# A change to a kernel

A Trainium2 kernel in Tile. Each change is traced through the code before it is run; then its result is given, and at the end why.

## The inputs

From the reference program:

~~~python
D_MODEL = 1024
BATCH = 1
SEQ = 512
DEPTH = 2
GRID_W = 64
CTX_LEN = 256
Q_BLOCK = 128
ROPE_THETA = 10000.0
EPS = 1e-6
N_MOD = 6
N_BRANCH = 3
CONV_DIM = 512
CONV_WIDTH = 31
MLA_HEADS = 8
MLA_Q_RANK = 384
MLA_KV_RANK = 256
MLA_NOPE = 64
MLA_ROPE = 32
MLA_V = 64
MLA_QK = MLA_NOPE + MLA_ROPE
GQA_HEADS = 8
GQA_KV_HEADS = 2
GQA_HEAD_DIM = 64
GQA_GROUP = GQA_HEADS // GQA_KV_HEADS
D_FF = 2816
FFN_CONV_WIDTH = 3
MLA_SCALE = MLA_QK ** -0.5
GQA_SCALE = GQA_HEAD_DIM ** -0.5
SECTION_WIDTHS = (2 * CONV_DIM, MLA_Q_RANK, MLA_KV_RANK, MLA_ROPE,
                  GQA_HEADS * GQA_HEAD_DIM, GQA_KV_HEADS * GQA_HEAD_DIM, GQA_KV_HEADS * GQA_HEAD_DIM,
                  N_BRANCH * D_MODEL)
IN_COLS = 2 * CONV_DIM + MLA_Q_RANK + MLA_KV_RANK + MLA_ROPE + (GQA_HEADS + 2 * GQA_KV_HEADS) * GQA_HEAD_DIM + N_BRANCH * D_MODEL
kernel_name = 'hybrid_conv_mla_gqa_dit_trunk'
~~~

The reference program's inputs, by name, type and shape:

~~~text
x: float32 [1, 512, 1024]
c: float32 [1, 1024]
ctx: float32 [1, 256, 1024]
c_ctx: float32 [1024]
w_mod: float32 [2, 1024, 6144]
b_mod: float32 [2, 6144]
g_norm1: float32 [2, 1024]
g_norm2: float32 [2, 1024]
w_in: float32 [2, 1024, 5536]
b_gate: float32 [2, 3072]
conv_dw_w: float32 [2, 31, 512]
conv_dw_b: float32 [2, 512]
conv_ln_g: float32 [2, 512]
conv_ln_b: float32 [2, 512]
w_conv_out: float32 [2, 512, 1024]
g_q_a: float32 [2, 384]
w_q_b: float32 [2, 384, 768]
g_kv_a: float32 [2, 256]
w_kv_b: float32 [2, 256, 1024]
g_mla_q: float32 [2, 96]
g_mla_k: float32 [2, 96]
w_mla_o: float32 [2, 512, 1024]
g_gqa_q: float32 [2, 64]
g_gqa_k: float32 [2, 64]
w_gqa_o: float32 [2, 512, 1024]
w_out: float32 [2, 1024, 1024]
w_up: float32 [2, 1024, 5632]
ffn_dw_w: float32 [2, 3, 5632]
ffn_dw_b: float32 [2, 5632]
w_down: float32 [2, 2816, 1024]
~~~

## The kernel

This version passes the check below. Parts that the changes do not touch are left out, as marked.

~~~python
from collections import deque
from contextlib import ExitStack
import concourse.bass as bass
import concourse.tile as tile
from concourse import mybir
from concourse._compat import with_exitstack
F32 = mybir.dt.float32
F32R = mybir.dt.float32r
I32 = mybir.dt.int32
AF = mybir.ActivationFunctionType
ALU = mybir.AluOpType
AX = mybir.AxisListType
L, D, NX, NCTX = 2, 1024, 512, 256
T = NX + NCTX
KD = D // 128
CW, CD = 31, 512
NH = 8
QK, NOPE, ROPE = 96, 64, 32
DFF = 2816
KF = DFF // 128
GROUPS = [6, 6, 5, 5]
EPS = 1e-6
MLA_SCALE = QK ** -0.5
GQA_SCALE = NOPE ** -0.5
RAW_BUFS, SPLIT_BUFS, BIG_BUFS, HALF_BUFS = 4, 4, 42, 11
LAG = 4
DVE_HI, DVE_LO = (0,), (5,)
V_BMOD, V_GN1, V_GN2, V_BG = 0, 48, 56, 64
V_CW, V_CB, V_LG, V_LB = 88, 212, 216, 220
V_GQA, V_GKVA, V_FW, V_FB, V_N = 224, 227, 229, 361, 405
G_MQ, G_MK, G_GQ, G_GK = 0, 96, 192, 256
XS, CS = (0, NX, 0), (NX, NCTX, 1)
XA, XB = (0, NX // 2, 0), (NX // 2, NX // 2, 0)
class Step:
    def __init__(self, blocks, fn, budget):
        self.blocks, self.fn, self.budget = blocks, fn, budget
class Feeder:
    def __init__(self, blocks, load, split):
        self.blocks, self.load, self.split = blocks, load, split
        self.n_load = self.n_split = self.n_take = self.n_done = 0
        self.raw, self.ready = {}, {}
        self.hold = 0
    def feed(self):
        moved = True
        while moved:
# ... lines 46 to 50 left out
            if self.n_split < self.n_load:
                if not self.blocks[self.n_split][2]:
                    self.n_split += 1
                    moved = True
# ... lines 55 to 58 left out
    def take(self, n):
        self.feed()
        r = []
        for i in range(self.n_take, self.n_take + n):
            r.append(self.ready[i] if self.blocks[i][2] else self.raw[i])
        self.n_take += n
        return r
    def release(self):
        if self.n_done < self.n_take:
            i = self.n_done
            (self.ready if self.blocks[i][2] else self.raw).pop(i)
            self.n_done += 1
            self.feed()
@with_exitstack
def trunk_kernel(ctx: ExitStack, tc: tile.TileContext, x_t, ctx_t, cc, vec, grow, ident, rope,
# ... lines 74 to 76 left out
    def nm(s):
        uid[0] += 1
        return f"{s}_{uid[0]}"
    const = ctx.enter_context(tc.tile_pool(name="const", bufs=1))
    rawp = ctx.enter_context(tc.tile_pool(name="rawp", bufs=RAW_BUFS))
    hip = ctx.enter_context(tc.tile_pool(name="hip", bufs=SPLIT_BUFS))
    lop = ctx.enter_context(tc.tile_pool(name="lop", bufs=SPLIT_BUFS))
    bigp = ctx.enter_context(tc.tile_pool(name="bigp", bufs=BIG_BUFS))
    pp = ctx.enter_context(tc.tile_pool(name="pp", bufs=HALF_BUFS))
    smp = ctx.enter_context(tc.tile_pool(name="smp", bufs=12))
    psp = ctx.enter_context(tc.tile_pool(name="psp", bufs=8, space=bass.MemoryType.PSUM))
    drp = ctx.enter_context(tc.tile_pool(name="drp", bufs=1, space=bass.MemoryType.DRAM))
    ctx.enter_context(tc.manual_schedule())
    def big(s, dt=F32):
        return bigp.tile([128, T], dt, tag="big", name=nm(s))
    def half(s, dt=F32):
        return pp.tile([128, 512], dt, tag="half", name=nm(s))
    def small(s):
        return smp.tile([128, 48], F32, tag="sm", name=nm(s))
    def psum(s):
        return psp.tile([128, 512], F32, tag="ps", name=nm(s))
    def dram(s, shape, dt=F32):
        return drp.tile(shape, dt, name=nm(s))
# ... lines 100 to 102 left out
    V, P = nc.vector, nc.gpsimd
    def cpA(o, i, scale=1.0):
        act(out=o, in_=i, func=AF.Copy, scale=scale)
    def cpV(o, i):
        V.tensor_copy(out=o, in_=i)
    def tt(e, o, a, b, op):
        e.tensor_tensor(out=o, in0=a, in1=b, op=op)
    def stt(o, a, s, b, op0, op1):
        V.scalar_tensor_tensor(out=o, in0=a, scalar=s, in1=b, op0=op0, op1=op1)
    def f(ap):
        return ap.bitcast(F32)
    def warm(func):
        act(out=small("warm")[:, 0:1], in_=ones[:, 0:1], func=func)
    idn = const.tile([128, 128], F32, name="idn")
    ones = const.tile([128, 128], F32, name="ones")
    cs = const.tile([128, KD, 32], F32, name="cs")
    vct = const.tile([128, V_N], F32, name="vct")
    vm = [const.tile([128, V_BG], F32, name=f"vm{l}") for l in range(L)]
    gg = const.tile([128, 320], F32, name="gg")
    mods = [const.tile([128, 48, 2], F32, name=f"mods{l}") for l in range(L)]
    am = [[const.tile([128, KD, 2], F32, name=f"am{l}{i}") for i in range(2)] for l in range(L)]
    mxs = [const.tile([128, 128], F32, name=f"mxs{i}") for i in range(2)]
    kr = const.tile([128, 6, ROPE], F32, name="kr")
    cct = const.tile([128, KD, 2], F32, name="cct")
# ... lines 127 to 133 left out
    def add(blocks, fn, budget=(0, 0)):
        steps.append(Step(blocks, fn, budget))
    def W(ap, n):
        return (ap, n, True)
    def R(ap, n):
        return (ap, n, False)
    def wload(blk):
        ap, n, _ = blk
        r = rawp.tile([128, 1024], F32, tag="raw", name=nm("raw"))
        dma(r[:, 0:n], ap)
        return r
    def wsplit(blk, r):
        n = blk[1]
        hi = hip.tile([128, 1024], F32R, tag="hi", name=nm("hi"))
        lo = lop.tile([128, 1024], F32R, tag="lo", name=nm("lo"))
        cpA(hi[:, 0:n], r[:, 0:n])
        tt(V, lo[:, 0:n], r[:, 0:n], f(hi[:, 0:n]), ALU.subtract)
        return hi, lo
    feeder = Feeder([], wload, wsplit)
    bgq, cvq = deque(), deque()
    def pump(bv, bp):
        while bgq and bv > 0:
            x = bgq.popleft()
            if x is None:
                break
            x[1]()
            bv -= x[0]
        while cvq and bp > 0:
            c, fn = cvq.popleft()
            fn()
            bp -= c
    def gemm(pss, wts, acts, kts=None):
        n = len(wts)
        for k in (range(n) if kts is None else kts):
            (wh, wl), (ah, al) = wts[k], acts[k]
            for j, (w, a) in enumerate(((wh, ah), (wh, al), (wl, ah))):
                for p, (c0, cn, _) in pss:
                    mm(p[:, 0:cn], lhsT=w, rhs=a[:, c0:c0 + cn],
                       start=(k == 0 and j == 0), stop=(k == n - 1 and j == 2))
    def ktiles(b, k0, n, m=128):
        hi, lo = b
        return [(hi[:, (k0 + k) * m:(k0 + k + 1) * m], lo[:, (k0 + k) * m:(k0 + k + 1) * m]) for k in range(n)]
    def rsqrt_parts(z, n):
        def start():
            v = z["v"]
            y, z["t"], h = small("rsy"), small("rst"), small("rsh")
            z["y"], z["h"] = y, h
            V.tensor_scalar(y[:, :n].bitcast(I32), v[:, :n].bitcast(I32), 1, None, op0=ALU.logical_shift_right)
            V.tensor_scalar(y[:, :n].bitcast(I32), y[:, :n].bitcast(I32), -1.0, float(0x5F3759DF),
                            op0=ALU.mult, op1=ALU.add)
            V.tensor_scalar(h[:, :n], v[:, :n], -0.5, None, op0=ALU.mult)
        def newton():
            y, t, h = z["y"], z["t"], z["h"]
            tt(V, t[:, :n], y[:, :n], y[:, :n], ALU.mult)
            tt(V, t[:, :n], t[:, :n], h[:, :n], ALU.mult)
            stt(y[:, :n], t[:, :n], 1.5, y[:, :n], ALU.add, ALU.mult)
        return [(0.6, start)] + [(0.8, newton)] * 3
    def rsqrt(v, n):
        z = {"v": v}
        for _, p in rsqrt_parts(z, n):
            p()
        return z["y"]
    def colsum(acc, t0, nt):
        p = psum("cs")
        for t in range(nt):
            mm(p[:, t:t + 1], lhsT=acc[:, (t0 + t) * 128:(t0 + t + 1) * 128], rhs=ones[:, 0:1], start=True, stop=True)
        return p
    def rstd(p, nt, d):
        v = small("rsv")
        V.tensor_scalar(v[:, :nt], p[:, :nt], 1.0 / d, EPS, op0=ALU.mult, op1=ALU.add)
        return rsqrt(v, nt)
    def bcast(o, r, t0, nt):
        for s0 in range(0, nt, 4):
            p = psum("bc")
            n = min(4, nt - s0)
            for t in range(n):
                mm(p[:, t * 128:(t + 1) * 128], lhsT=r[:, s0 + t:s0 + t + 1].to_broadcast([128, 128]),
                   rhs=idn[:], start=True, stop=True)
            cpA(o[:, (t0 + s0) * 128:(t0 + s0 + n) * 128], p[:, 0:n * 128])
    class SumSq:
        def __init__(self):
            self.acc, self.seen = big("ssq"), set()
        def add(self, srcs):
            fresh = [s for s in srcs if s[1] not in self.seen]
            rest = [s for s in srcs if s[1] in self.seen]
            for s, c0, n in fresh:
                act(out=self.acc[:, c0:c0 + n], in_=s, func=AF.Square)
                self.seen.add(c0)
            if rest:
                sq = big("sq")
                for s, c0, n in rest:
                    act(out=sq[:, c0:c0 + n], in_=s, func=AF.Square)
                    tt(V, self.acc[:, c0:c0 + n], self.acc[:, c0:c0 + n], sq[:, c0:c0 + n], ALU.add)
    class Norm:
        def __init__(self, l, which, X, chunks):
            self.l, self.which, self.X, self.chunks = l, which, X, chunks
            self.ss, self.r, self.rb, self.H = SumSq(), {}, None, None
        def square(self, k, cis):
            self.ss.add([(self.X[k][:, c0:c0 + n], c0, n) for c0, n, _ in (self.chunks[i] for i in cis)])
        def sums(self, ci):
            c0, n, _ = self.chunks[ci]
            self.r[ci] = rstd(colsum(self.ss.acc, c0 // 128, n // 128), n // 128, D)
        def spread(self, ci):
            c0, n, _ = self.chunks[ci]
            if self.rb is None:
                self.rb = big("rb")
            bcast(self.rb, self.r[ci], c0 // 128, n // 128)
# ... lines 241 to 260 left out
    def first_quad(b, norm, tiles, done):
        H = norm.H
        ws = [ktiles(x, 0, KD) for x in b]
        late = len(norm.chunks) > 1 and 1 not in norm.r
        for ci, ch in enumerate(norm.chunks):
            ps = [[(p, s) for p, s in t if s == ch] for t in tiles]
# ... lines 267 to 324 left out
    def bg_step(n=1):
        for _ in range(n):
            if bg:
                mod_step(*bg.pop(0))
    st = {}
# ... lines 330 to 349 left out
    def setup_sq(_):
        for k in range(KD):
            st["n1"].square(k, [0, 1])
    def setup_norm(_):
        for ci in range(2):
            st["n1"].sums(ci)
    def setup_norm2(_):
        for ci in range(2):
            st["n1"].spread(ci)
    def layer(l):
# ... lines 360 to 367 left out
        def vcol(o):
            return vv[:, o:o + 1]
        def gain_load(_):
            if l > 0:
                dma(vct[:], vec[l])
            else:
                st["n1"].apply(0)
                st["n1"].apply(1)
        add([], gain_load)
        def late_loads(_):
            dma(gg[:], grow[l:l + 1, :].to_broadcast([128, 320]))
            tt(V, gg[:, G_MQ:G_MQ + NOPE], gg[:, G_MQ:G_MQ + NOPE], gg[:, G_MK:G_MK + NOPE], ALU.mult)
            st["rp"] = big("rp")
            dma(st["rp"][:], rope)
            if l == 0:
                dma(vm[1][:], vec[1, :, 0:V_BG])
        def glu_g(j, pg):
            sg = big("sg")
            for p, s in pg:
                act(out=sg[:, s[0]:s[0] + s[1]], in_=p[:, 0:s[1]], func=AF.Sigmoid)
            st["sg"] = sg
# ... lines 389 to 397 left out
                def fn():
                    d = i - CW // 2
                    w = vcol(V_CW + j * CW + i)
                    tmp = big("ct") if onpool else None
                    for s in qseg:
                        a0, a1 = s[0] + max(0, -d), s[0] + s[1] - max(0, d)
                        if tmp is None:
                            stt(acc[:, a0:a1], y[:, a0 + d:a1 + d], w, acc[:, a0:a1], ALU.mult, ALU.add)
                        else:
                            cpA(tmp[:, a0:a1], y[:, a0 + d:a1 + d], w)
                            tt(P, acc[:, a0:a1], acc[:, a0:a1], tmp[:, a0:a1], ALU.add)
# ... lines 409 to 412 left out
        def glu0(b):
            n1 = st["n1"]
            tiles = [[(psum("gl"), s) for s in qseg] for _ in range(4)]
            def done(i):
                (glu_a if i % 2 else glu_g)(i // 2, tiles[i])
            first_quad(b, n1, tiles, done)
            st["H"] = n1.H
            st.pop("n1")
            st.pop("X")
        add([W(w_a[l, i], 1024) for i in range(4)], glu0)
        for j in range(2, 4):
            def gfn(b, j=j):
                pg = [(psum("gg"), s) for s in qseg]
                gemm(pg, ktiles(b[0], 0, KD), st["H"])
                glu_g(j, pg)
            def afn(b, j=j):
                pa = [(psum("ga"), s) for s in qseg]
                gemm(pa, ktiles(b[0], 0, KD), st["H"])
                glu_a(j, pa)
# ... lines 432 to 454 left out
        def tok(wsrc, nb, kper, ncols, nt, evac, pre=None, tb=None):
            acc = {}
            for bi in range(nb):
                def fn(b, bi=bi):
                    H = st["H"]
# ... lines 460 to 477 left out
        def lat_rstd():
            st["rqa"] = rstd(colsum(st.pop("qass").acc, 0, nq), nq, 384)
            st["rkva"] = rstd(colsum(st.pop("kvass").acc, 0, 6), 6, 256)
        def kkv_evac(t, p):
            if t == 0:
                st["gt"] = [big("gt") for _ in range(6)]
            c = cpV if t == 5 else cpA
            c(kr[:, t, :], p[:, 0:32])
            c(st["gt"][t][:, 512:768], p[:, 32:288])
        def gq_evac(t, p):
            (cpA if t % 2 else cpV)(st["gt"][t][:, 0:512], p[:])
# ... lines 489 to 491 left out
        def rope_kr():
            rp = st["rp"].rearrange("p (t c) -> p t c", c=192)
            q4, tmp = ROPE // 4, half("rt")
            tv = tmp[:, 0:4 * ROPE].rearrange("p (t a b e) -> p t a b e", t=4, a=2, b=2)
            v = kr[:, 0:4, :]
            v5 = v.rearrange("p t (a b e) -> p t a b e", a=2, b=2)
            s5 = rp[:, :, ROPE:2 * ROPE].rearrange("p t (a b e) -> p t a b e", a=2, b=2)
            for a in range(2):
                for bb in range(2):
                    tt(P, tv[:, :, a, bb, :], v5[:, :, a, 1 - bb, :], s5[:, :, a, bb, :], ALU.mult)
            tt(P, v, v, rp[:, :, 0:ROPE], ALU.mult)
            tt(P, v, v, tmp[:, 0:4 * ROPE].rearrange("p (t e) -> p t e", t=4), ALU.add)
# ... lines 504 to 518 left out
        def head_ss(view, nh, hd, dst):
            sq = half("hs") if nh * hd <= 512 else big("hs")
            sv = sq[:, 0:nh * hd].rearrange("p (h e) -> p h e", h=nh)
            act(out=sv, in_=view, func=AF.Square)
            V.tensor_reduce(out=dst, in_=sv, axis=AX.X, op=ALU.add)
        def qproj(b):
            qa = st["qa"]
            Q = [big("qm") for _ in range(nq)]
# ... lines 527 to 544 left out
            def a(t):
                def fn():
                    if t == 0:
                        ss[0] = small("qss")
                    head_ss(st["Q"][t].rearrange("p (h e) -> p h e", h=8), 8, QK, ss[0][:, t * 8:t * 8 + 8])
                return fn
            def b():
                r3 = small("rqb")
                cpV(r3[:, 0:n].rearrange("p (t h) -> p t h", h=8),
                    st["rqa"][:, 0:nq].unsqueeze(2).to_broadcast([128, nq, 8]))
                v = small("qv")
                tt(V, v[:, :n], ss[0][:, :n], r3[:, :n], ALU.mult)
                tt(V, v[:, :n], v[:, :n], r3[:, :n], ALU.mult)
                V.tensor_scalar(v[:, :n], v[:, :n], 1.0 / QK, EPS, op0=ALU.mult, op1=ALU.add)
                y[0] = rsqrt(v, n)
                tt(V, y[0][:, :n], y[0][:, :n], r3[:, :n], ALU.mult)
            def c(t):
                def fn():
                    qv = st["Q"][t].rearrange("p (h e) -> p h e", h=8)
                    for h in range(8):
                        stt(qv[:, h, :], qv[:, h, :], y[0][:, t * 8 + h:t * 8 + h + 1], gg[:, G_MQ:G_MQ + QK],
                            ALU.mult, ALU.mult)
                    if t < 4:
                        rope_tok(V, qv[:, :, NOPE:QK], 8, ROPE, t, 0)
                return fn
# ... lines 570 to 577 left out
                def view(t, c0=c0, nh=nh):
                    return st["gt"][t][:, c0:c0 + nh * 64].rearrange("p (h e) -> p h e", h=nh)
                def a(t, nh=nh, ss=ss, view=view):
                    def fn():
                        if t == 0:
                            ss[0] = small("gss")
                        head_ss(view(t), nh, 64, ss[0][:, t * nh:(t + 1) * nh])
                    return fn
                def b(n=n, ss=ss, y=y):
                    v = small("gv")
                    V.tensor_scalar(v[:, :n], ss[0][:, :n], 1.0 / 64, EPS, op0=ALU.mult, op1=ALU.add)
                    y[0] = rsqrt(v, n)
                def c(t, nh=nh, g0=g0, y=y, view=view):
                    def fn():
                        qv = view(t)
                        for h in range(nh):
                            stt(qv[:, h, :], qv[:, h, :], y[0][:, t * nh + h:t * nh + h + 1], gg[:, g0:g0 + 64],
                                ALU.mult, ALU.mult)
                        if t < 4:
                            rope_tok(V, qv, nh, 64, t, 64)
                    return fn
# ... lines 599 to 620 left out
            def a():
                t0, t1 = big("la"), big("lb")
                tt(V, t0[:, :nT], acc[0][:, :nT], acc[3][:, :nT], ALU.add)
                tt(V, t1[:, :nT], acc[1][:, :nT], acc[2][:, :nT], ALU.add)
                tt(V, t0[:, :nT], t0[:, :nT], t1[:, :nT], ALU.add)
                z["s"] = t0
            def b():
                z["pm"] = [(psum("mu"), s) for s in qseg]
                for p, s in z["pm"]:
                    mm(p[:, 0:s[1]], lhsT=ones[:], rhs=z["s"][:, s[0]:s[0] + s[1]], start=True, stop=True)
                z["ss"] = SumSq()
            def c(j):
                def fn():
                    for p, s in z["pm"]:
                        cc_ = slice(s[0], s[0] + s[1])
                        stt(acc[j][:, cc_], p[:, 0:s[1]], -1.0 / CD, acc[j][:, cc_], ALU.mult, ALU.add)
                    z["ss"].add([(acc[j][:, s[0]:s[0] + s[1]], s[0], s[1]) for s in qseg])
                return fn
            def d():
                z["r"] = rstd(colsum(z["ss"].acc, 0, nq), nq, CD)
            def e():
                z["rb"] = big("lrb")
                bcast(z["rb"], z["r"], 0, nq)
            def g(j):
                def fn():
                    a_, sg = acc[j], [half("lsg") for _ in qseg]
                    hi, lo = big("ch", F32R), big("cl", F32R)
                    stt(a_[:, :nT], a_[:, :nT], vcol(V_LG + j), z["rb"][:, :nT], ALU.mult, ALU.mult)
                    for (c0, n, i), t in zip(qseg, sg):
                        act(out=t[:, 0:n], in_=a_[:, c0:c0 + n], func=AF.Sigmoid, bias=vcol(V_LB + j))
                        stt(a_[:, c0:c0 + n], a_[:, c0:c0 + n], vcol(V_LB + j), t[:, 0:n], ALU.add, ALU.mult)
                    cpA(hi[:, :nT], a_[:, :nT])
                    tt(P, lo[:, :nT], a_[:, :nT], f(hi[:, :nT]), ALU.subtract)
                    z["o", j] = hi, lo
                return fn
            def spill(j):
                def fn():
                    for i, t in enumerate(z.pop(("o", j))):
                        dma(cv_d[l][j][i][:, :nT], f(t[:, :nT]))
                return fn
# ... lines 661 to 673 left out
        def gate_spill():
            for d, o in st.get("gs", []):
                dma(d, o)
            st["gs"] = []
        def gate(i):
            br, m = i % 3, i // 3
            def fn(b):
                gate_spill()
                pz = [(psum("gt"), s) for s in qseg]
                gemm(pz, ktiles(b[0], 0, KD), st["H"])
                for p, s in pz:
                    o = half("go")
                    act(out=o[:, 0:s[1]], in_=p[:, 0:s[1]], func=AF.Sigmoid, bias=vcol(V_BG + br * KD + m))
                    st["gs"].append((gate_d[l][m][br][:, s[0]:s[0] + s[1]], o[:, 0:s[1]]))
                if not (bgq or cvq or st.get("ln")):
                    st["ln"] = True
                    ln_start(None)
# ... lines 691 to 695 left out
        def attn_pre(_):
            st.pop("H"), st.pop("ln")
            gate_spill()
        add([], attn_pre)
        def kvproj(b):
            A = Attention()
# ... lines 702 to 705 left out
            K = [big("km") for _ in range(6)]
            VT = []
            for t in range(6):
# ... lines 709 to 727 left out
                stt(vc_[:, o:o + 320].rearrange("p (h e) -> p h e", e=64), p3[:, 3:8, :], r[:, t:t + 1],
                    f(v3[:, 3:8, 0:64]), ALU.mult, ALU.subtract)
                VT.append((va, vc_, o))
                A.prologue(t + 1)
            st["K"], st["VT"] = K, VT
            k_post()
        add([W(w_kvb[l, k], 1024) for k in range(2)], kvproj)
# ... lines 735 to 737 left out
            def a(t):
                def fn():
                    if t == 0:
                        z["ss"] = small("kss")
                    head_ss(K[t].rearrange("p (h e) -> p h e", h=8)[:, :, 0:NOPE], 8, NOPE,
                            z["ss"][:, t * 8:t * 8 + 8])
                return fn
            def b():
                sr, sq = small("krs"), half("krq")
                z["sr"] = sr
                sv = sq[:, 0:192].rearrange("p (t e) -> p t e", t=6)
                act(out=sv, in_=kr[:], func=AF.Square)
                V.tensor_reduce(out=sr[:, 0:6], in_=sv, axis=AX.X, op=ALU.add)
                tt(P, kr[:], kr[:], gg[:, G_MK + NOPE:G_MK + QK].unsqueeze(1).to_broadcast([128, 6, ROPE]), ALU.mult)
                rope_kr()
                st.pop("rp")
            def b1():
                r3, s3, v = small("rkb"), small("skb"), small("kv")
                z["r3"], z["v"], sr = r3, v, z["sr"]
                cpV(r3[:].rearrange("p (t h) -> p t h", h=8), r[:, 0:6].unsqueeze(2).to_broadcast([128, 6, 8]))
                cpV(s3[:].rearrange("p (t h) -> p t h", h=8), sr[:, 0:6].unsqueeze(2).to_broadcast([128, 6, 8]))
                tt(V, v[:], z["ss"][:], r3[:], ALU.mult)
                tt(V, v[:], v[:], r3[:], ALU.mult)
                tt(V, v[:], v[:], s3[:], ALU.add)
                V.tensor_scalar(v[:], v[:], 1.0 / QK, EPS, op0=ALU.mult, op1=ALU.add)
            def b2():
                z["yr"] = small("kyr")
                tt(V, z["yr"][:], z["y"][:], z["r3"][:], ALU.mult)
            def c(t):
                def fn():
                    kv = K[t].rearrange("p (h e) -> p h e", h=8)
                    tt(P, kv[:, :, 0:NOPE], kv[:, :, 0:NOPE],
                       z["yr"][:, t * 8:t * 8 + 8].unsqueeze(2).to_broadcast([128, 8, NOPE]), ALU.mult)
                    tt(P, kv[:, :, NOPE:QK], kr[:, t, :].unsqueeze(1).to_broadcast([128, 8, ROPE]),
                       z["y"][:, t * 8:t * 8 + 8].unsqueeze(2).to_broadcast([128, 8, ROPE]), ALU.mult)
                return fn
# ... lines 774 to 776 left out
        def transp(dst, src, t0, n, rows):
            p = psum("tp")
            for i in range(n):
                nc.tensor.transpose(p[0:rows, i * 128:(i + 1) * 128], src(t0 + i), idn[:])
            dst(p, slice(t0 * 128, (t0 + n) * 128), n * 128)
# ... lines 782 to 795 left out
            def mcat(self, x):
                mx = mxs[0 if x else 1]
                n = 4 if x else 2
                mv = mx.rearrange("p (a b) -> p a b", b=32)[:, 0:n, 0]
                m3 = self.m2[:, 0:2 * n].rearrange("p (a b) -> p a b", b=2)
                if x:
                    tt(V, mv, m3[:, :, 0], m3[:, :, 1], ALU.max)
                else:
                    cpV(mv, m3[:, :, 0])
            def fin(self, x):
                mx = mxs[0 if x else 1]
                p = psum("mt")
                nc.tensor.transpose(p[:, 0:128], mx[:], idn[:])
                for i in range(4 if x else 2):
                    c0 = (0 if x else 512) + i * 128
                    cpA(self.mrow(slice(c0, c0 + 128)), p[32 * i:32 * i + 1, 0:128], -1.0)
        class GHead(Head):
            scale = GQA_SCALE
            def __init__(self, h):
                self.idx = self.h = h
                self.kv = h // 4
            def trans_a(self):
                h, kv = self.h, self.kv
                if h % 4 == 0:
                    kk, kl = big("kk", F32R), big("kl", F32R)
                    def ksrc(t):
                        return st["gt"][t][:, 512 + 64 * kv:576 + 64 * kv]
                    def kdst(p, c, n):
                        cpA(kk[0:64, c], p[0:64, 0:n])
                        tt(V, kl[0:64, c], p[0:64, 0:n], f(kk[0:64, c]), ALU.subtract)
                        cpV(kk[64:128, c], f(kk[0:64, c]))
                    transp(kdst, ksrc, 0, 4, 64)
                    transp(kdst, ksrc, 4, 2, 64)
                    dma(f(kl[64:65, :]), ones_d)
                    st["gk"] = kk, kl
                self.kk, self.kl = st["gk"]
            def trans_b(self):
                h = self.h
                qs, q2 = big("qs", F32R), big("q2", F32R)
                self.qs, self.q2 = qs, q2
                def src(t):
                    return st["gt"][t][:, 64 * h:64 * h + 64]
                def dst(p, c, n):
                    cpA(qs[0:64, c], p[0:64, 0:n])
                    tt(V, qs[64:128, c], p[0:64, 0:n], f(qs[0:64, c]), ALU.subtract)
                    cpV(q2[0:64, c], f(qs[0:64, c]))
                transp(dst, src, 0, 4, 64)
                if not last:
                    transp(dst, src, 4, 2, 64)
            def maxq(self, t):
                return self.qs[:, t * 128:(t + 1) * 128], self.kk
            def mrow(self, c):
                return self.q2[64:65, c]
            def passes(self, kc, qc):
                return ((self.kk[:, kc], self.qs[:, qc]), (self.kl[0:65, kc], self.q2[0:65, qc]))
            def v(self, t):
                a, o = st["vg"][t]
                kv = self.kv
                return a[:, o + 65 * kv:o + 65 * kv + 65], a[:, o + 130 + 64 * kv:o + 194 + 64 * kv]
        class MHead(Head):
            scale = MLA_SCALE
            def __init__(self, h):
                self.idx, self.h = h + 8, h
            def mk(self, srct, hi, lo, nt):
                def src(t):
                    return srct[t][:, self.h * QK:(self.h + 1) * QK]
                def dst(p, c, n):
                    cpA(hi[0:QK, c], p[0:QK, 0:n])
                    tt(V, lo[0:QK, c], p[0:QK, 0:n], f(hi[0:QK, c]), ALU.subtract)
                transp(dst, src, 0, 4, QK)
                if nt > 4:
                    transp(dst, src, 4, 2, QK)
            def trans_a(self):
                self.kh, self.kl = big("kh", F32R), big("kl", F32R)
                dma(f(self.kh[96:97, :]), ones_d)
                self.mk(st["K"], self.kh, self.kl, 6)
            def trans_b(self):
                self.qh, self.ql = big("qh", F32R), big("ql", F32R)
                self.mk(st["Q"], self.qh, self.ql, nq)
            def maxq(self, t):
                return self.qh[0:QK, t * 128:(t + 1) * 128], self.kh[0:QK, :]
            def mrow(self, c):
                return self.qh[96:97, c]
            def passes(self, kc, qc):
                return ((self.kh[0:QK, kc], self.ql[0:QK, qc]), (self.kl[0:QK, kc], self.qh[0:QK, qc]),
                        (self.kh[0:97, kc], self.qh[0:97, qc]))
            def v(self, t):
                va, vc_, o = st["VT"][t]
                h = self.h
                lo = va[:, 520 + 64 * h:584 + 64 * h] if h < 3 else vc_[:, o + 64 * (h - 3):o + 64 * (h - 2)]
                return va[:, 65 * h:65 * h + 65], lo
        class Attention:
            def __init__(self):
                self.heads = [GHead(h) for h in range(8)] + [MHead(h) for h in range(8)]
                self.units = [(t, True) for t in range(6)] + ([] if last else [(4, False)])
                self.U, self.rc, self.rb, self.pr = {}, {}, {}, None
                self.o = {}
                self.fast = (14, 15)
                st["om"] = []
            def prologue(self, i):
                hd = self.heads[0]
                if i == 0:
                    warm(AF.Exp)
                    hd.trans_a()
                    hd.trans_b()
                elif i == 2:
                    for t in range(4):
                        hd.max_rows(t)
                    self.heads[1].trans_a()
                    self.heads[1].trans_b()
                elif i == 5:
                    hd.fin(True)
            def score(self, hd, u):
                t, x = u
                p = psum("st")
                if x:
                    ops = hd.passes(slice(t * 128, t * 128 + 128), slice(0, 512))
                    for i, (a, b) in enumerate(ops):
                        mm(p[:], lhsT=a, rhs=b, start=(i == 0), stop=(i == len(ops) - 1))
                else:
                    for e in range(2):
                        ops = hd.passes(slice((4 + e) * 128, (5 + e) * 128), slice(512, 768))
                        for i, (a, b) in enumerate(ops):
                            mm(p[:, e * 256:(e + 1) * 256], lhsT=a, rhs=b, start=(i == 0), stop=(i == len(ops) - 1))
                e, hi, lo = half("pe"), half("ph", F32R), half("pl", F32R)
                act(out=e[:], in_=p[:], func=AF.Exp, scale=hd.scale)
                if t not in DVE_HI:
                    act(out=hi[:], in_=p[:], func=AF.Exp, scale=hd.scale)
                return e, hi, lo
            def low(self, u, pr):
                t, x = u
                e, hi, lo = pr
                if t in DVE_HI:
                    cpV(hi[:], e[:])
                tt(V if t in DVE_LO else P, lo[:], e[:], f(hi[:]), ALU.subtract)
            def pv(self, hd, u, pr):
                t, x = u
                _, hi, lo = pr
                h = hd.idx
                if x:
                    if t == 0:
                        self.U[h] = big("u")
                        self.o[0] = psum("ox")
                    o = self.o[0]
                    vh, vl = hd.v(t)
                    mm(o[0:65, :], lhsT=vh, rhs=hi[:], start=(t == 0), stop=False)
                    mm(o[0:64, :], lhsT=vl, rhs=hi[:], start=False, stop=False)
                    mm(o[0:65, :], lhsT=vh, rhs=lo[:], start=False, stop=(t == 5))
                    if t == 5:
                        cpV(self.U[h][0:65, 0:512], o[0:65, :])
                else:
                    o = psum("oc")
                    for e in range(2):
                        vh, vl = hd.v(4 + e)
                        c = slice(e * 256, (e + 1) * 256)
                        mm(o[0:65, 0:256], lhsT=vh, rhs=hi[:, c], start=(e == 0), stop=False)
                        mm(o[0:64, 0:256], lhsT=vl, rhs=hi[:, c], start=False, stop=False)
                        mm(o[0:65, 0:256], lhsT=vh, rhs=lo[:, c], start=False, stop=(e == 1))
                    cpV(self.U[h][0:65, 512:768], o[0:65, 0:256])
                if u == self.units[-1] and h not in self.fast:
                    self.norm1(h)
            def norm1(self, h):
                sd, w = s_d[l][h], nT // 128
                dma(sd[0:1, :nT], self.U[h][64:65, :nT])
                self.rc[h] = small("rc")
                dma(self.rc[h][:, 0:w], sd[0, :nT].rearrange("(p w) -> p w", w=w))
            def norm2(self, h):
                sd, w, r = s_d[l][h], nT // 128, self.rc.pop(h)
                V.reciprocal(r[:, 0:w], r[:, 0:w])
                dma(sd[1, :nT].rearrange("(p w) -> p w", w=w), r[:, 0:w])
                self.rb[h] = big("rb")
                dma(self.rb[h][0:64, :nT], sd[1:2, :nT].to_broadcast([64, nT]))
            def quick_a(self, h):
                p, r = psum("nt"), small("qr")
                n = nT // 128
                for t in range(n):
                    mm(p[:, t:t + 1], lhsT=self.U[h][64:65, t * 128:(t + 1) * 128], rhs=ones[64:65, 0:1],
                       start=True, stop=True)
                V.reciprocal(r[:, 0:n], p[:, 0:n])
                self.rc[h] = r
            def quick_b(self, h):
                o, u, r = 64 * (h % 2), self.U.pop(h), self.rc.pop(h)
                if h % 2 == 0:
                    self.pr = u
                for c0, n, _ in qseg:
                    p = psum("nb")
                    for t in range(n // 128):
                        w = c0 // 128 + t
                        mm(p[0:64, t * 128:(t + 1) * 128], lhsT=r[:, w:w + 1].to_broadcast([128, 64]), rhs=idn[:],
                           start=True, stop=True)
                    tt(V, self.pr[o:o + 64, c0:c0 + n], u[0:64, c0:c0 + n], p[0:64, 0:n], ALU.mult)
            def norm3(self, h):
                o, u = 64 * (h % 2), self.U.pop(h)
                if h % 2 == 0:
                    self.pr = u
                tt(V, self.pr[o:o + 64, :nT], u[0:64, :nT], self.rb.pop(h)[0:64, :nT], ALU.mult)
            def norm4(self, h):
                if h % 2 == 0:
                    return
                j, pr = h // 2, self.pr
                hi, lo = big("oh", F32R), big("ol", F32R)
                cpV(hi[:, :nT], pr[:, :nT])
                tt(V, lo[:, :nT], pr[:, :nT], f(hi[:, :nT]), ALU.subtract)
                if h < 8:
                    dma(og_d[l][j][0][:, :nT], f(hi[:, :nT]))
                    dma(og_d[l][j][1][:, :nT], f(lo[:, :nT]))
                else:
                    st["om"].append((hi, lo))
            def reload(self, n):
                q = st.setdefault("rl", [(k, d, j, i) for k, d in (("cvo", cv_d), ("ogo", og_d)) for j in range(4)
                                         for i in range(2)])
                for _ in range(min(n, len(q))):
                    k, d, j, i = q.pop(0)
                    t = big("rel", F32R)
                    dma(f(t[:, :nT]), d[l][j][i][:, :nT])
                    lst = st.setdefault(k, [])
                    if i == 0:
                        lst.append([t])
                    else:
                        lst[-1].append(t)
                if not q:
                    st.pop("rl")
            def run(self, _):
                nu = len(self.units)
                seq = [(h, i) for h in range(16) for i in range(nu)]
                prs = {}
                for g in range(len(seq) + LAG):
                    h, i = seq[g] if g < len(seq) else (16, g - len(seq))
                    hd = self.heads[h] if h < 16 else None
                    nx = self.heads[h + 1] if h + 1 < 16 else None
                    if nx and i == nu - 1:
                        nx.fin(True)
                    if hd:
                        prs[g] = self.score(hd, self.units[i])
                    if g >= LAG:
                        ph, pi = seq[g - LAG]
                        self.pv(self.heads[ph], self.units[pi], prs.pop(g - LAG))
                    n2 = self.heads[h + 2] if h + 2 < 16 else None
                    if nx:
                        if i < 4:
                            nx.max_rows(i)
                    if n2 and i == nu - 3:
                        n2.trans_a()
                    if n2 and i == nu - 2:
                        n2.trans_b()
                    if hd and not last:
                        if i == 0:
                            hd.max_rows(4)
                        if i == 1:
                            hd.max_rows(5)
                        if i == 3:
                            hd.fin(False)
                    if hd:
                        self.low(self.units[i], prs[g])
                    if 2 <= h < 16:
                        if last and i == 0:
                            self.norm2(h - 2)
                        if i == (3 if last else 2):
                            self.norm3(h - 2)
                        if i == (4 if last else 3):
                            self.norm4(h - 2)
                    if not last and 1 <= h < 15 and i == nu - 1:
                        self.norm2(h - 1)
                    if h < 6 and i in (1, 3, 5):
                        pump(0.5, 0)
                    if h == 6 and i == 0:
                        while bgq:
                            pump(1e9, 0)
                    if h == 8 and i == LAG:
                        for k in ("gt", "vg", "gk"):
                            st.pop(k)
                    if h == 14 and i == 1:
                        st.pop("Q"), st.pop("K")
                    if (h == 14 and i >= 2) or h == 15:
                        self.reload(2)
                    if h == 15 and i == nu - 2:
                        self.quick_a(14)
                    if h == 15 and i == nu - 1:
                        self.quick_b(14)
                    if h == 16 and i == 1:
                        gates_a(0)
                        gates_b(0)
                st.pop("VT")
                self.heads = None
        add([], lambda b: st["A"].run(b))
        def gates_a(m):
            r = {}
            for br in (0, 2):
                r[br, 0] = half("gx")
                dma(r[br, 0][:], gate_d[l][m][br][:, 0:512])
            if not last:
                t = half("gc")
                for i, br in enumerate((0, 2)):
                    r[br, 1] = t[:, i * 256:(i + 1) * 256]
                    dma(r[br, 1], gate_d[l][m][br][:, 512:768])
            st["ga", m] = r
        def gates_b(m):
            r = {(1, 0): half("gx")}
            dma(r[1, 0][:], gate_d[l][m][1][:, 0:512])
            if not last:
                r[1, 1] = half("gc")
                dma(r[1, 1][:, 0:256], gate_d[l][m][1][:, 512:768])
            st["gb", m] = r
        def merge_a(m):
            def fn(b):
                if m == 0:
                    st["mg"] = []
                if m + 1 < KD:
                    gates_a(m + 1)
                if m > 0:
                    gates_b(m)
                g = st.pop(("ga", m))
                tot = big("mt")
                for i, (br, acts) in enumerate(((0, st["cvo"]), (2, st["ogo"]))):
                    pss = [(psum("bx"), s) for s in qseg]
                    gemm(pss, ktiles(b[0], 4 * i, 4), acts)
                    if (m, i) == (0, 0):
                        st["A"].quick_a(15)
                    tmp = tot if i == 0 else big("mu")
                    for p, s in pss:
                        c = slice(s[0], s[0] + s[1])
                        tt(V, tmp[:, c], p[:, 0:s[1]], g[br, s[2]][:, 0:s[1]], ALU.mult)
                tt(P, tot[:, :nT], tmp[:, :nT], tot[:, :nT], ALU.add)
                st["tot", m] = tot
                if m == KD - 1:
                    st.pop("cvo"), st.pop("ogo")
            add([W(w_br[l, m, :, 0:1024], 1024)], fn)
        def merge_b(m):
            def fn(b):
                g = st.pop(("gb", m))
                tot, tmp = st.pop(("tot", m)), big("mu")
                pss = [(psum("bx"), s) for s in qseg]
                gemm(pss, ktiles(b[0], 0, 4), st["om"])
                hi, lo = big("mh", F32R), big("ml", F32R)
                for p, s in pss:
                    c = slice(s[0], s[0] + s[1])
                    tt(V, tmp[:, c], p[:, 0:s[1]], g[1, s[2]][:, 0:s[1]], ALU.mult)
                    tt(V, tot[:, c], tmp[:, c], tot[:, c], ALU.add)
                    cpA(hi[:, c], tot[:, c])
                    tt(V if m == 7 else P, lo[:, c], tot[:, c], f(hi[:, c]), ALU.subtract)
                st["mg"].append((hi, lo))
                if m >= KD - 2:
                    X = st.setdefault("X", [])
                    for k in range(4 * (m - KD + 2), 4 * (m - KD + 3)):
                        t = big("x")
                        if l == 0:
                            dma(t[:, 0:NX], x_t[k * 128:(k + 1) * 128, :])
                            dma(t[:, NX:T], ctx_t[k * 128:(k + 1) * 128, :])
                        else:
                            dma(t[:, :nT], x_d[k][:, :nT])
                        X.append(t)
                if m == 0:
                    warm(AF.Silu)
                if m == KD - 1:
                    st.pop("om")
                    st["nn"] = Norm(l, 1, st["X"], n2seg)
            add([W(w_br[l, m, :, 1024:1536], 512)], fn)
        def tail_a(_):
            st["A"].quick_b(15)
            st["A"].norm4(15)
            st.pop("A")
        merge_a(0)
        add([], tail_a)
        merge_a(1)
        for m in range(KD):
            merge_b(m)
            if m + 2 < KD:
                merge_a(m + 2)
        def update(m, pss, gcol):
            for p, s in pss:
                c = slice(s[0], s[0] + s[1])
                x = st["X"][m]
                stt(x[:, c], p[:, 0:s[1]], mods[l][:, gcol + m, s[2]:s[2] + 1], x[:, c], ALU.mult, ALU.add)
        def project(wsrc, nk, key, gcol, norm, segs, after, on_end):
            def pair(m):
                def fn(b):
                    acts = st[key][:nk]
                    pz = [[(psum("pz"), s) for s in qseg] for _ in range(2)]
                    ws = [ktiles(b[i], 0, nk) for i in range(2)]
                    for i in range(2):
                        gemm(pz[i], ws[i], acts, range(nk - 1))
                    for i in range(2):
                        gemm(pz[i], ws[i], acts, [nk - 1])
                        feeder.release()
                        update(m + i, pz[i], gcol)
                        if norm:
                            st[norm].square(m + i, [0, 1])
                        after(m + i)
                    if m + 2 == KD:
                        on_end()
                add([W(wsrc(m + i), nk * 128) for i in range(2)], fn)
            def quad(m):
                def fn(b):
                    acts = st[key][:nk]
                    ws = [ktiles(b[i], 0, nk) for i in range(4)]
                    N = st[norm]
                    for ci, s in enumerate(segs):
                        for i in range(4):
                            pz = [(psum("pz"), s)]
                            gemm(pz, ws[i], acts)
                            update(m + i, pz, gcol)
                            N.square(m + i, [ci])
                            if ci == 1:
                                after(m + i)
                                if i == 0:
                                    N.sums(0)
                                if i == 1:
                                    N.spread(0)
                                    N.apply(0, range(2))
                                if i == 2:
                                    N.apply(0, range(2, 4))
                                if i == 3:
                                    N.apply(0, range(4, KD))
                                feeder.release()
                    on_end()
                add([W(wsrc(m + i), nk * 128) for i in range(4)], fn)
            if norm:
                pair(0)
                pair(2)
                quad(4)
            else:
                for m in range(0, KD, 2):
                    pair(m)
        def end_o():
            st.pop("mg")
            st["G"] = []
        project(lambda m: w_o[l, m], KD, "mg", 16, "nn", n2seg, lambda m: None, end_o)
        def ffn_half(j, i, pz):
            acc = big("fc")
            o = V_FW + 3 * (j + i * KF)
            for p, s in pz:
                c = slice(s[0], s[0] + s[1])
                act(out=acc[:, c], in_=p[:, 0:s[1]], func=AF.Identity, scale=vcol(o + 1), bias=vcol(V_FB + j + i * KF))
            for p, s in pz:
                c0, n = s[0], s[1]
                stt(acc[:, c0 + 1:c0 + n], p[:, 0:n - 1], vcol(o), acc[:, c0 + 1:c0 + n], ALU.mult, ALU.add)
            for p, s in pz:
                c0, n = s[0], s[1]
                stt(acc[:, c0:c0 + n - 1], p[:, 1:n], vcol(o + 2), acc[:, c0:c0 + n - 1], ALU.mult, ALU.add)
            return acc
        def ffn_g(j, pz):
            acc = ffn_half(j, 1, pz)
            act(out=acc[:, :nT], in_=acc[:, :nT], func=AF.Silu)
            st["fg"] = acc
        def ffn_a(j, pz):
            acc, g = ffn_half(j, 0, pz), st.pop("fg")
            tt(V, acc[:, :nT], acc[:, :nT], g[:, :nT], ALU.mult)
            hi, lo = big("gh", F32R), big("gl", F32R)
            cpA(hi[:, :nT], acc[:, :nT])
            tt(P, lo[:, :nT], acc[:, :nT], f(hi[:, :nT]), ALU.subtract)
            st["G"].append((hi, lo))
        def up(j):
            if j == 0:
                def fn(b):
                    n2 = st["nn"]
                    tiles, full = [], []
                    for i in range(4):
                        if last:
                            p = psum("up")
                            tiles.append([(p[:, s[0]:s[0] + s[1]], s) for s in n2seg])
                            full.append([(p, XS)])
                        else:
                            full.append([(psum("up"), s) for s in qseg])
                            tiles.append(full[-1])
                    def done(i):
                        (ffn_a if i % 2 else ffn_g)(i // 2, full[i])
                    first_quad(b, n2, tiles, done)
                    st["H2"] = n2.H
                    st.pop("nn")
                add([W(w_up[l, i], 1024) for i in range(4)], fn)
            elif j > 1:
                def one(i):
                    def fn(b):
                        pz = [(psum("up"), s) for s in qseg]
                        gemm(pz, ktiles(b[0], 0, KD), st["H2"])
                        (ffn_a if i else ffn_g)(j, pz)
                    add([W(w_up[l, 2 * j + i], 1024)], fn, (1, 0))
                one(0)
                one(1)
                bg_step()
        j0 = done = 0
        for gi, gn in enumerate(GROUPS):
            end = gi == len(GROUPS) - 1
# ... lines 1279 to 1281 left out
            def after_d(m, end=end):
                x = st["X"][m]
                if end and last:
                    dma(out[m * 128:(m + 1) * 128, :], x[:, :NX])
                elif end:
                    dma(x_d[m][:], x[:])
            def end_d(gn=gn, end=end):
                del st["G"][:gn]
            if end:
                def ending(_):
                    st.pop("H2")
                    if not last:
                        warm(AF.Sigmoid)
                        st["n1"] = Norm(1, 0, st["X"], aseg)
                add([], ending)
            project(lambda m, j0=j0, gn=gn: w_dn[l, m, :, j0 * 128:(j0 + gn) * 128], gn, "G", 40,
                    "n1" if end and not last else None, aseg, after_d, end_d)
            j0 += gn
    add([], setup)
# ... lines 1301 to 1321 left out
    def kt(w, k, n):
        l = w.shape[0]
        return w.reshape(l, k, 128, n // 128, 128).transpose(0, 3, 2, 1, 4).reshape(l, n // 128, 128, k * 128)
    def pk(v, k):
        return v.reshape(L, k, 128).transpose(0, 2, 1)
# ... lines 1327 to 1371 left out
_ORDER = ["x_t", "ctx_t", "cc", "vec", "grow", "ident", "rope", "w_mod", "w_a", "w_gq", "w_kkv", "w_gate",
          "w_qb", "w_kvb", "w_br", "w_o", "w_up", "w_dn"]
def kernel(**inputs):
# ... lines 1375 to 1382 left out
    for name in _ORDER:
        a = prepared[name]
        arrays[f"in_{name}_dram"] = a
        args.append(nc.dram_tensor(f"in_{name}_dram", a.shape, _mybir.dt.from_np(a.dtype), kind="ExternalInput").ap())
    args.append(nc.dram_tensor("out_0_dram", (D, NX), _mybir.dt.from_np(_np.dtype("float32")), kind="ExternalOutput").ap())
# ... lines 1388 to 1393 left out
~~~

## The check

Each version is built for the chip and then run in the instruction-level simulator with its race detector on. The run must end, and the outputs must be finite and agree with the reference within bounds. A version can fail by a data race, a semaphore race, a deadlock, NaN or inf, wrong values, a read of memory that it has not written, or a refusal by the build. The simulator fills memory that was never written with NaN and refuses most reads of bytes that still belong to an earlier tile. Tile gives a tile its slot at its first write; tiles of one tag take their slots in the order in which the code first writes them, while other ready work may be reordered; a deadlock over slots is found when the kernel is built.

## Change 1, to the kernel above

~~~diff
--- before.py
+++ after.py
@@ -1013,8 +1013,6 @@
                         lst.append([t])
                     else:
                         lst[-1].append(t)
-                if not q:
-                    st.pop("rl")
             def run(self, _):
                 nu = len(self.units)
                 seq = [(h, i) for h in range(16) for i in range(nu)]
@@ -1064,10 +1062,10 @@
                     if h == 8 and i == LAG:
                         for k in ("gt", "vg", "gk"):
                             st.pop(k)
-                    if h == 14 and i == 1:
+                    if h == 13 and i == nu - 1:
                         st.pop("Q"), st.pop("K")
-                    if (h == 14 and i >= 2) or h == 15:
-                        self.reload(2)
+                    if (h == 13 and i == nu - 1) or h in (14, 15):
+                        self.reload(1 if h == 15 or 1 < i < nu - 1 else 2)
                     if h == 15 and i == nu - 2:
                         self.quick_a(14)
                     if h == 15 and i == nu - 1:
@@ -1075,7 +1073,7 @@
                     if h == 16 and i == 1:
                         gates_a(0)
                         gates_b(0)
-                st.pop("VT")
+                st.pop("VT"), st.pop("rl")
                 self.heads = None
         add([], lambda b: st["A"].run(b))
         def gates_a(m):
~~~

### Trace

1. Hunks in the diff's order.
 - `reload`: the `if not q: st.pop("rl")` goes. It touches the Python list `st["rl"]` and, through it, the number of `big("rel")` tiles (tag "big", 42 slots) and their loads from `cv_d` and `og_d`.
 - `run`: the pop of `st["Q"]` and `st["K"]` moves from h == 14, i == 1 to h == 13, i == nu-1. Reloads start there too, with one or two per step.
 - End of `run`: `st.pop("rl")` is added beside `st.pop("VT")`.

2. Does each layer load all 16 entries (2 keys × 4 j × 2 i)?
 - Layer 0 has nu = 7. h = 13, i = 6 gives 2. At h = 14, i = 0, 1, 6 give 2 each and i = 2..5 give 1 each, so 10. That makes 12. h = 15 gives 1 per step over 7 steps, so the list is empty after i = 3.
 - Layer 1 has nu = 6. h = 13, i = 5 gives 2. At h = 14, i = 0, 1, 5 give 6 and i = 2, 3, 4 give 3, so the running total is 11. h = 15 ends the list at i = 4, within its six steps.
 - Both reach 16. Entries pop as i = 0 then i = 1 for each j, so every list element is `[hi, lo]`, as `(ah, al) = acts[k]` needs.

3. What happens on calls after the list is empty? `setdefault` returns the existing `[]`, and `range(min(n, 0))` does nothing. The old code deleted the key and rebuilt it on the next call, loading surplus tiles that were appended past index 3, or carrying a partial list into layer 1. `gemm` reads only `len(wts)` = 4 entries, so the surplus was never read. Now the key is popped once at the end of `run`, where it exists because `reload` was called; layer 1 builds a fresh list. `st["cvo"]` and `st["ogo"]` are popped in `merge_a(7)`, so they start fresh as well.

4. Is `st["Q"]` or `st["K"]` read after the earlier pop? `MHead.trans_a` reads K and `trans_b` reads Q. The last head, 15, is `n2` at h = 13, with `trans_a` at i = nu-3 and `trans_b` at i = nu-2. Both precede i = nu-1. `max_rows` uses `maxq`, which returns `qh` and `kh`. The Q normalisation that reads `st["Q"]` is background work, and bgq is emptied by `while bgq: pump(1e9, 0)` at h = 6. No later printed read remains.

5. Are the DRAM sources written before the earlier reads? The first eight entries are `cv_d`. Its writer is `spill`, whose enqueueing lines are left out; bgq is empty after h = 6. `og_d` is written in `norm4(h)` for h < 8; the last, h = 7, is traced at h = 9. The first `ogo` load is the ninth entry, at h = 14. The definitions of `cv_d` and `og_d` are left out; their writers and readers keep their trace order, and nothing in the diff alters how those accesses are tracked. The Trainium skill's DMA page warns that a dependent DMA must wait on the first one's completion; Tile places that wait on tracked tiles.

6. Can the earlier loads exhaust the 42 "big" slots? Live tiles by last access, layer 0:
 - After h = 13, i = 6: VT about 9 (partly left out: six `va`, and `vc_` at offsets), om 4, heads 14 and 15 8, U12, U13, rb12 3. Q and K (12 tiles) are past their last read. Sum 24, plus 2 reloads = 26.
 - h = 14, i = 6: VT 9, om 4, heads 8, U12, U13, U14, rb13 4, reloads 12. Sum 37.
 - h = 15, i = 3: VT 9, om 4, head 15 4, U12, U13, U14 3, new oh and ol 2, reloads 16. Sum 38.
 - i = 4: U12 and U13 are dead and U15 is born: 9 + 6 + 4 + 2 + 16 = 37.

7. Layer 1: at the end of h = 14, 9 + 4 + 8 + 3 + 11 = 35. At h = 15, i = 4: 9 + 4 + 4 + U12, U14, U15 3 + oh, ol 2 + 16 = 38. Could retention by `self.heads` break this count? Sixteen heads would hold 20 + 32 = 52 tiles, more than 42, so slots cannot hang on those references. With at most about 38 live, a new slot waits only on earlier accesses, so no wait cycle forms.

8. Are operands or engines new? Each reload is the same `dma(f(t[:, :nT]), ...)` from DRAM into SBUF; only its place changes. No PSUM tile and no compute instruction is added.

9. No fault was found. The riskiest new access is the pair of reload tiles at h = 13, i = nu-1; it is closed by `trans_b` for head 15 at i == nu-2 having already finished with Q, and by the slot peak of about 38 against 42. The forecast is that the version passes.

Verdict before the run: it passes the check (chance of passing: 94 in 100).

### Result

The version passed the check.

## Why change 1 passed

A near version deadlocked:

~~~text
DeadlockException: Deadlock detected!
Tile u_1510_6972 (needed by I-7107, InstTensorCopy from kernel.py::107) is waiting for a slot of tag 'big' of pool 'bigp' (bufs=42); all of that tag's slots are held by kh_1455_6790, kh_1512_6977, kl_1456_6791, kl_1513_6978, km_757_4519, km_758_4520, km_759_4521, km_760_4522, km_761_4523, km_762_4524, oh_1447_6772, ol_1448_6773, qh_1464_6820, qh_1521_7007, ql_1465_6821, ql_1522_7008, qm_406_2121, qm_407_2122, qm_408_2123, qm_409_2124, qm_410_2125, qm_411_2126, rb_1530_7046, rel_1321_6358, rel_1343_6428, rel_1380_6551, rel_1400_6615, rel_1437_6738, rel_1459_6806, rel_1496_6929, rel_1516_6993, u [cut]
[cut]
~~~

From that version to this one:

~~~diff
--- before.py
+++ after.py
@@ -1014,6 +1014,4 @@
                     else:
                         lst[-1].append(t)
-                if not q:
-                    st.pop("rl")
             def run(self, _):
                 nu = len(self.units)
@@ -1065,8 +1063,8 @@
                         for k in ("gt", "vg", "gk"):
                             st.pop(k)
-                    if h == 14 and i == 1:
+                    if h == 13 and i == nu - 1:
                         st.pop("Q"), st.pop("K")
-                    if (9 <= h < 14 and i in (2, 4)) or (h == 14 and i >= 2) or h == 15:
-                        self.reload(1)
+                    if (h == 13 and i == nu - 1) or h in (14, 15):
+                        self.reload(1 if h == 15 or 1 < i < nu - 1 else 2)
                     if h == 15 and i == nu - 2:
                         self.quick_a(14)
@@ -1076,5 +1074,5 @@
                         gates_a(0)
                         gates_b(0)
-                st.pop("VT")
+                st.pop("VT"), st.pop("rl")
                 self.heads = None
         add([], lambda b: st["A"].run(b))
~~~

The easiest place to break is the "big" tag, 42 slots, while K and Q (12 tiles) still wait for head 15's `trans_a` and `trans_b`, at h = 13, i = nu-3 and nu-2. The line that keeps it right is `(h == 13 and i == nu - 1) or h in (14, 15)`: no reload tile takes a slot before those reads are issued.

The near version also loaded at `9 <= h < 14 and i in (2, 4)`. Its message shows eight `rel` tiles beside six `km` and six `qm`. The tile numbering fits `u_1510` being U12 of layer 0. Its first write is the `cpV` under `t == 5`, traced at h = 13, i = 2.

A likely count of holders then is: heads 13 and 14 8, K and Q 12, `oh`/`ol` 2, `rb` 1, rel 8, VT about 9, U10 and U11 2, which makes 42. The list is cut, so VT and the U tiles are inferred. U10, U11 and `rb` are released only by `norm3(11)` and `norm4(11)`, Vector work traced after that copy; K and Q only by later transposes. Without the eight loads the same point holds about 34.

The rule (slot at first write, in code order) is the check's, and the message fits it: `u_1510` waits at its copy while `kh_1512`, made later, already holds a slot.

On a chip. No chip run of this version is shown, and a pass in the simulator leaves that open.

The trace in hindsight. The forecast was right. Step 4 decided it, with the counts of steps 6 and 7, which are partly wrong.

Step 6: "U15 is born" at h = 15, i = 4 is false; U is first written at `t == 5`, so U15 comes at h = 16, i = 2, and "= 37" is 36. At h = 14, i = 6 U14 is unwritten: 36, not 37. At h = 15, i = 3 U13 is counted though its last read is `norm3(13)` at i = 2: 37, not 38. At h = 13, i = 6 "U12, U13, rb12 3" should be 2, which makes 25; head 13's 4 tiles, last scored in that step, are rightly out of a count taken after it.

Step 7: "35" is 34 with head 14, last scored in that step, still counted; "U12, U14, U15 3" is 2, giving 37.

Neither step counted layer 0's h = 13, i = 4, about 36 with K and Q both live and head 15's `kh` and `kl` new; K has its last read there. VT rests on left-out lines, as does step 5's `spill` enqueueing. The pass settles both doubts for the checker.

To carry over. When loads are moved earlier into a shared-tag pool, count the slots at the first write of each later tile, taking U at its evacuating copy and not at its `big` call. Check whether the long-lived tiles, here K and Q, have had their last read by then.
